# A change to a kernel

A Trainium2 kernel in Tile for eight cores. Each change is traced through the code before it is run; then its result is given, and at the end why.

## The inputs

From the reference program:

~~~python
D_MODEL = 1024
BATCH = 1
SEQ = 1024
DEPTH = 1
PLE_DIM = 256
D_MIX = D_MODEL
GDN_HEADS = 4
GDN_DK = 128
GDN_DV = 128
GDN_QK_W = GDN_HEADS * GDN_DK
GDN_V_W = GDN_HEADS * GDN_DV
GDN_CONV = 4
GDN_CHUNK = 64
CONF_CH = D_MIX - GDN_V_W
CONF_WIDTH = 31
N_GROUPS = 8
EXPERTS_PER_GROUP = 8
N_EXPERTS = N_GROUPS * EXPERTS_PER_GROUP
TOP_K = 2
D_EXPERT = 256
MOE_BLOCK = 128
EPS = 1e-6
IN_COLS = 2 * GDN_QK_W + 2 * GDN_V_W + 2 * GDN_HEADS + 2 * CONF_CH
kernel_name = 'hybrid_gdn_conformer_hmoe_block'
_drawn_inputs = setup_float32
def setup_float32(seed: int = 0) -> dict:
    key = jax.random.key(0)
    ks = jax.random.split(key, 24)
    f32 = jnp.float32
    def nrm(k, shape, scale):
        return jax.random.normal(k, shape, f32) * scale
    def gain(k, shape):
        return 1.0 + 0.05 * jax.random.normal(k, shape, f32)
    dt = jnp.exp(jax.random.uniform(ks[5], (DEPTH, GDN_HEADS), f32, np.log(1e-3), np.log(1e-1)))
    return {
        'x': nrm(ks[0], (BATCH, SEQ, D_MODEL), 1.0),
        'p': nrm(ks[1], (DEPTH, BATCH, SEQ, PLE_DIM), 1.0),
        'g_mix': gain(ks[2], (DEPTH, D_MODEL)),
        'w_in': nrm(ks[3], (DEPTH, D_MODEL, IN_COLS), D_MODEL ** -0.5),
        'w_conv_qkv': nrm(ks[4], (DEPTH, GDN_CONV, 2 * GDN_QK_W + GDN_V_W), GDN_CONV ** -0.5),
        'a_log': jnp.log(jax.random.uniform(ks[6], (DEPTH, GDN_HEADS), f32, 1.0, 16.0)),
        'dt_bias': dt + jnp.log(-jnp.expm1(-dt)),
        'g_gdn_out': gain(ks[7], (DEPTH, GDN_DV)),
        'b_glu': nrm(ks[8], (DEPTH, 2 * CONF_CH), 0.02),
        'w_conv_dw': nrm(ks[9], (DEPTH, CONF_WIDTH, CONF_CH), CONF_WIDTH ** -0.5),
        'b_conv_dw': nrm(ks[10], (DEPTH, CONF_CH), 0.02),
        'ln_conv_g': gain(ks[11], (DEPTH, CONF_CH)),
        'ln_conv_b': nrm(ks[12], (DEPTH, CONF_CH), 0.02),
        'w_out': nrm(ks[13], (DEPTH, D_MIX, D_MODEL), D_MIX ** -0.5),
        'g_moe': gain(ks[14], (DEPTH, D_MODEL)),
        'w_group_router': nrm(ks[15], (DEPTH, D_MODEL, N_GROUPS), D_MODEL ** -0.5),
        'w_expert_router': nrm(ks[16], (DEPTH, D_MODEL, N_EXPERTS), D_MODEL ** -0.5),
        'w_up': nrm(ks[17], (DEPTH, N_EXPERTS, D_MODEL, 2 * D_EXPERT), D_MODEL ** -0.5),
        'w_down': nrm(ks[18], (DEPTH, N_EXPERTS, D_EXPERT, D_MODEL), D_EXPERT ** -0.5),
        'g_ple': gain(ks[19], (DEPTH, D_MODEL)),
        'w_ple_gate': nrm(ks[20], (DEPTH, D_MODEL, D_MODEL), D_MODEL ** -0.5),
        'w_ple_proj': nrm(ks[21], (DEPTH, PLE_DIM, D_MODEL), PLE_DIM ** -0.5),
        'g_final': gain(ks[22], (D_MODEL,)),
    }
def setup_float32(seed=0):
    import zlib
    import numpy as np
    out = dict(_drawn_inputs(seed))
    spreads = {}
    factors = {'b_glu': 3.714, 'ln_conv_b': 4.496, 'g_ple': 6.908}
    for name, (base, spread) in spreads.items():
        noise = np.random.default_rng([zlib.crc32(name.encode()), seed]).standard_normal(out[name].shape)
        drawn = base * np.exp(spread * noise) if base else spread * noise
        out[name] = __import__('jax').numpy.asarray(drawn.astype(out[name].dtype))
    for name, factor in factors.items():
        out[name] = (out[name] * factor).astype(out[name].dtype)
    return out
def setup_inputs():
    return {k: jnp.asarray(v).astype(jnp.bfloat16) for k, v in setup_float32(0).items()}
~~~

## The kernel

This version passes the check below. Parts that the changes do not touch are left out, as marked.

~~~python
import math
import concourse.bass as bass
from concourse import mybir
from concourse.masks import make_identity
from concourse.libnrt import PhysicalAddress, get_dma_mask_from_physical, logical_to_physical_core_id
A = mybir.AluOpType
F = mybir.ActivationFunctionType
X = mybir.AxisListType
f32 = mybir.dt.float32
bf = mybir.dt.bfloat16
u32 = mybir.dt.uint32
ALL = [list(range(8))]
EPS = 1e-6
CAP = 16
def input_shard_spec():
    h4 = ("core_a", "core_b")
    return {
        "w_conv_dw": (None, None, h4),
        "b_conv_dw": (None, h4),
    }
def kernel(tc, ins, outs):
    nc = tc.nc
    out = outs[0]
    V, S, G, T = nc.vector, nc.scalar, nc.gpsimd, nc.tensor
# ... lines 25 to 34 left out
    with P0c as P0, PSc as PS:
        def ps(tag="ps"):
            return PS.tile([128, 512], f32, name=tag, tag=tag, bufs=5 if tag == "ps" else 3)
        def psb(tag="ps"):
            return PS.tile([128, 1024], bf, name=tag + "b", tag=tag, bufs=5 if tag == "ps" else 3)
        def a2a(o, i, pat="R P S F -> S P R F", rep=False):
            with tc.collective(replica_groups=ALL, shared_outs=[o], sems=1) as cc:
                (recv,) = cc.sems
                if rep:
                    inc = cc.remote_dma_broadcast_einops(o, i, remote_sem=recv, repeat=pat)
                else:
                    inc = cc.remote_dma_broadcast_einops(o, i, remote_sem=recv, rearrange=pat)
                cc.wait_inc(recv, inc, acquire=[o])
        t = lambda n, s, d=bf: P0.tile(s, d, name=n)
# ... lines 49 to 72 left out
        q1 = lambda n, s, d=bf: P1.tile(s, d, name=n)
        f2 = lambda n: P1.tile([128, 512], f32, name=n, tag="f2", bufs=4)
        PEc = tc.sbuf_pool(name="pe", bufs=1, side="right")
        PE_ = PEc.__enter__()
        qe = lambda n, s, d=bf: PE_.tile(s, d, name=n)
        wo = q1("wo", [128, 8, 1024])
        xm = PE_.tile([128, 4, 1024], bf, name="xm", tag="xmdw")
# ... lines 80 to 93 left out
        def ldw(b):
            nc.sync.dma_start(out=wi[:, b, :, :], in_=wik[:, :, bass.ds(hd * 128 + cols[b], 128)])
# ... lines 96 to 128 left out
        def ldu(e):
            nc.sync.dma_start(out=wu[:, e], in_=wup[bass.ds(pid * 64 + 8 * e, 8)].rearrange("k p c -> p k c"))
        def sel(o, pat, op, base, cm, fill=0.0):
            G.affine_select(o, o, pattern=pat, compare_op=op, fill=fill, base=base, channel_multiplier=cm)
# ... lines 133 to 157 left out
        jk_ = lambda: P1.tile([128, 1024], bf, name="junk", tag="f2", bufs=4)
        def tr_x(src, P, c0, w):
            pt = psb()
            for k in range(8):
                T.transpose(pt[:, k * 128 : k * 128 + w], src[:, k * 128 : k * 128 + 128], ident[0:P, 0:P])
            V.tensor_tensor(
                n1[:, :, c0 : c0 + w],
                pt[:].rearrange("p (k t) -> p k t", k=8)[:, :, 0:w],
                gA[:, 0:8].unsqueeze(2).broadcast_to([128, 8, w]),
                A.mult,
            )
# ... lines 169 to 178 left out
        R = qe("R", [128, 544], f32)
# ... lines 180 to 219 left out
        kq = q1("kq", [128, 2, 512])
        kT, qT = kq[:, 0, :], kq[:, 1, :]
        vt = q1("vt", [128, 512])
        dq = qe("dq", [128, 12, 128])
        ba = q1("ba", [128, 4, 8], f32)
# ... lines 225 to 228 left out
        gt = P1.tile([128, 2, 4, 128], bf, name="gt", tag="f2", bufs=4)
# ... lines 230 to 233 left out
        LT = q1("LT", [128, 4, 128])
# ... lines 235 to 248 left out
        fz = lambda n: P1.tile([128, 512], f32, name=n, tag="fz", bufs=3)
        wu = t("wu", [128, 8, 8, 512])
        wd = [None]
        def ldu(e):
            nc.sync.dma_start(out=wu[:, e], in_=wup[bass.ds(pid * 64 + 8 * e, 8)].rearrange("k p c -> p k c"))
        def ldd(e):
            nc.sync.dma_start(out=wd[0][:, e], in_=wdn[bass.ds(pid * 16 + 2 * e, 2)].rearrange("k p c -> p k c"))
        def ldue(es, src):
            for e in es:
                G.tensor_copy(wu[0:1, e, 0, 0:1], src)
            for e in es:
                ldu(e)
# ... lines 261 to 265 left out
        AT = q1("AT", [128, 2, 4, 128])
# ... lines 267 to 271 left out
        Yt = q1("Yt", [128, 512])
        zs = q1("zs", [128, 512])
        Sin = q1("Sin", [128, 128])
        o2 = q1("o2", [128, 512])
# ... lines 276 to 283 left out
        with tc.manual_schedule(engines={mybir.EngineType.PE, mybir.EngineType.DVE, mybir.EngineType.Activation}):
            class Fill:
                def __init__(self):
                    self.items, self.pos, self.q, self.done = [], 0, [], set()
                def take(self, n):
                    while self.pos < len(self.items):
                        w, fn = self.items[self.pos]
                        if w and n <= 0:
                            return
                        n -= w
                        self.pos += 1
                        fn()
                def slot(self, n=1):
                    for _ in range(n):
                        if self.q:
                            name, fn = self.q.pop(0)
                            fn()
                            self.done.add(name)
                def need(self, name):
                    while name not in self.done:
                        if self.q:
                            self.slot()
                        else:
                            assert self.pos < len(self.items), name
                            self.take(1)
                def group(self, mms, parts, after=()):
                    def first(fn=mms[0][1]):
                        for x in after:
                            self.need(x)
                        fn()
                    self.items += [(mms[0][0], first)] + mms[1:]
                    self.items.append((0, lambda: self.q.extend(parts)))
            FL = Fill()
            def mm8(b, hf, tile):
                c = slice(272 * hf, 272 * hf + 272)
                def one(k):
                    if k == 0:
                        tile[0] = ps("pf" if b else "ps")
                    T.matmul(tile[0][:, 0:272], lhsT=wi[:, b, k, :], rhs=n1[:, k, c], start=(k == 0), stop=(k == 7))
                return [(1, lambda k=k: one(k)) for k in range(8)]
            def rawev(b, hf, tile):
                c = slice(272 * hf, 272 * hf + 272)
                return lambda: V.tensor_tensor(raw[:, b, c], tile[0][:, 0:272], R[:, c], A.mult)
            pcs = {}
            def conv4m(b, i):
                if i == 0:
                    pcs[b] = ps("pf" if b else "ps")
                db = [1, 0, 2][b]
                T.matmul(pcs[b][:], lhsT=dq[:, 3 * i + db, :], rhs=raw[:, b, 29 + i : 29 + i + 512], start=(i == 0), stop=(i == 3))
            ths = {}
            def conv4t(b):
                ths[b] = f2("th")
                S.activation(ths[b][:], pcs[b][:], F.Tanh, scale=0.5)
            def conv4v(b):
                dst = vt[:] if b == 2 else kq[:, b, :]
                V.scalar_tensor_tensor(dst, ths[b][:], 1.0, pcs[b][:], A.add, A.mult)
            pba = ps("pf")
            pwx = ps()
            def baproj(i):
                for k in range(8):
                    T.matmul(pba[:, 8 * i : 8 * i + 8], lhsT=n1[:, k, 32 + 128 * i : 160 + 128 * i], rhs=wba[:, k, :], start=(k == 0), stop=(k == 7))
            def warm(n, w=512):
                for _ in range(n):
                    T.matmul(pwx[:, 0:w], lhsT=ident[:], rhs=xm[:, 0, 0:w], start=True, stop=True)
            warm(2)
            baproj(0)
            baproj(1)
            pvq = psb()
            T.transpose(pvq[:, 0:20], vA[0:20, :], ident[0:20, 0:20])
            V.tensor_copy(gA[:, 8:20], pvq[:, 8:20])
            for db in (1, 2, 0):
                G.tensor_tensor(
                    dq[:].rearrange("p (i b) c -> p b i c", b=3)[:, db],
                    ident[:].unsqueeze(1).broadcast_to([128, 4, 128]),
                    gA[:, 8:20].rearrange("p (i b) -> p b i", b=3)[:, db].unsqueeze(2).broadcast_to([128, 4, 128]),
                    A.mult,
                )
            tk = [[None], [None]]
            for kind, fn in mm8(0, 0, tk[0]):
                fn()
            baproj(2)
            baproj(3)
            S.activation(al4[:], al4[:], F.Exp)
            S.activation(rs[:], ss[:], F.Ln, bias=epsc[:], scale=1.0 / 1024)
            S.activation(rs[:], rs[:], F.Exp, scale=-0.5)
            for i in range(2):
                S.activation(dR[:, i, :], ident[:], F.Copy, scale=rs[:, i : i + 1])
            V.tensor_tensor(rs[:, 4:5], rs[:, 4:5], jcol[:], A.mult)
            for i in (2, 3):
                V.tensor_scalar(dR[:, i, :], ident[:], rs[:, i : i + 1], None, A.mult)
            V.tensor_scalar(dRh[:], ident[0:32, 0:32], rs[0:32, 4:5], None, A.mult)
            pR, pRh = ps("pf"), ps("pf")
            for i in range(4):
                T.matmul(pR[:, 128 * i : 128 * i + 128], lhsT=onef[:], rhs=dR[:, i, :], start=True, stop=True)
            T.matmul(pRh[:, 0:32], lhsT=onef[0:32, :], rhs=dRh[:], start=True, stop=True)
            V.tensor_copy(sc[:, 20:21], dt4[:, bass.ds(vhd, 1)])
            V.tensor_copy(sc[:, 21:22], al4[:, bass.ds(vhd, 1)])
            V.tensor_tensor(ba[:], pba[:, 0:32].rearrange("p (i c) -> p i c", c=8), rs[:, 0:4].unsqueeze(2).broadcast_to([128, 4, 8]), A.mult)
            V.tensor_scalar(y.unsqueeze(2), ba[:, :, bass.ds(vhd + 4, 1)], sc[:, 20:21], None, A.add)
            V.scalar_tensor_tensor(ay, y, -1.0, y, A.mult, A.max)
            S.activation(ay, ay, F.Exp, scale=-1.0)
            S.activation(ay, ay, F.Ln, bias=1.0)
            S.activation(R[:, 32:544], pR[:], F.Copy)
            S.activation(R[:, 0:32], pRh[:, 0:32], F.Copy)
            S.preload_act_table_set("exp_and_others")
            V.tensor_copy(bet.unsqueeze(2), ba[:, :, bass.ds(vhd, 1)])
            for kind, fn in mm8(0, 1, tk[1]):
                fn()
            V.scalar_tensor_tensor(g, y, 0.0, ay, A.max, A.add)
            V.tensor_scalar(g, g, sc[:, 21:22], -1.0, A.mult, A.mult)
            V.tensor_copy(gb[:, 0], g)
            V.tensor_tensor(gl[:], g, gb[:, 0], A.subtract)
            V.tensor_copy(gb[:, 1], gl[:])
            rawev(0, 0, tk[0])()
            rawev(0, 1, tk[1])()
            S.activation(bet, bet, F.Tanh, scale=0.5)
            for i in range(4):
                V.tensor_scalar(gt[:, 0, i, :], tri[:], g[:, i : i + 1], None, A.mult)
                V.tensor_scalar(gt[:, 1, i, :], tri[:], gl[:, i : i + 1], None, A.mult)
            pg = ps()
            for a in range(2):
                for x_, mk in enumerate((tri[:], sbd[:], hsel[:, 0, :], hsel[:, 1, :])):
                    T.matmul(pg[:, 4 * x_ : 4 * x_ + 4], lhsT=mk, rhs=gb[:, a], start=(a == 0 and x_ == 0), stop=(a == 1 and x_ == 3), skip_group_check=True)
            S.activation(eg, pg[:, 0:16], F.Exp)
            tiles = {n: [None] for n in ("v1", "v0", "g1", "g0", "u1", "u0", "q1", "q0", "z")}
            tg, tu, zt = {}, {}, {}
            def z_one(k):
                if k == 0:
                    tiles["z"][0] = ps("pf")
                T.matmul(tiles["z"][0][:], lhsT=wi[:, 5, k, :], rhs=n1[:, k, 32:544], start=(k == 0), stop=(k == 7))
            def z_a():
                zt["r"] = fz("zr")
                V.tensor_tensor(zt["r"][:], tiles["z"][0][:], R[:, 32:544], A.mult)
            def z_b():
                zt["t"] = fz("tz")
                S.activation(zt["t"][:], zt["r"][:], F.Tanh, scale=0.5)
            def z_c():
                V.scalar_tensor_tensor(zs[:], zt["t"][:], 1.0, zt["r"][:], A.add, A.mult)
            def g_a(hf):
                tg[hf] = fz("tg")
                V.tensor_tensor(tg[hf][:, 0:272], tiles["g%d" % hf][0][:, 0:272], R[:, 272 * hf : 272 * hf + 272], A.mult)
            def g_b(hf):
                S.activation(tg[hf][:, 0:272], tg[hf][:, 0:272], F.Tanh, scale=0.5, bias=bgh)
                G.tensor_scalar(tg[hf][:, 0:272], tg[hf][:, 0:272], 1.0, None, A.add)
            def u_a(hf):
                tu[hf] = fz("tu")
                V.tensor_tensor(tu[hf][:, 0:272], tiles["u%d" % hf][0][:, 0:272], R[:, 272 * hf : 272 * hf + 272], A.mult)
            def u_b(hf):
                c = slice(272 * hf, 272 * hf + 272)
                V.scalar_tensor_tensor(u[:, c], tu[hf][:, 0:272], bu, tg[hf][:, 0:272], A.add, A.mult)
                if hf == 0:
                    V.tensor_scalar(u[:, 0:32], u[:, 0:32], jcol[:], None, A.mult)
            def u_c(hf):
                lo, hi = (272, 544) if hf else (2, 272)
                for b in range(2):
                    V.tensor_copy(u2[0:64, b, lo:hi], u[64 * b : 64 * b + 64, lo:hi])
                    l1 = max(lo, 3)
                    V.tensor_copy(u2[64:128, b, l1 - 1 : hi - 1], u[64 * b : 64 * b + 64, l1:hi])
            pcv = [None]
            def tap(g_):
                if g_ == 0:
                    pcv[0] = ps("pf")
                for b in range(2):
                    T.matmul(pcv[0][64 * b : 64 * b + 64, :], lhsT=dw2[:, b, g_, :], rhs=u2[:, b, 2 + 2 * g_ : 514 + 2 * g_], start=(g_ == 0), stop=(g_ == 15), tile_position=(0, 64 * b))
            FL.group(mm8(2, 1, tiles["v1"]), [("v1", rawev(2, 1, tiles["v1"]))])
            FL.group(mm8(2, 0, tiles["v0"]), [("v0", rawev(2, 0, tiles["v0"]))])
            FL.group(mm8(4, 1, tiles["g1"]), [("g1", lambda: g_a(1))], ["v1"])
            FL.group([(2, lambda i=i: conv4m(2, i)) for i in range(4)], [("c2", lambda: conv4t(2)), ("vt", lambda: conv4v(2))], ["v0"])
            FL.group(mm8(3, 1, tiles["u1"]), [("u1", lambda: u_a(1)), ("gb1", lambda: g_b(1))], ["g1"])
            FL.group(mm8(1, 1, tiles["q1"]), [("q1", rawev(1, 1, tiles["q1"])), ("ub1", lambda: u_b(1))], ["vt"])
            FL.group(mm8(1, 0, tiles["q0"]), [("q0", rawev(1, 0, tiles["q0"])), ("uc1", lambda: u_c(1))], ["u1"])
            FL.group([(2, lambda k=k: z_one(k)) for k in range(3)], [], ["q1"])
            FL.group([(2, lambda i=i: conv4m(1, i)) for i in range(4)], [("c1", lambda: conv4t(1)), ("qT", lambda: conv4v(1))], ["q0"])
            FL.group([(2, lambda k=k: z_one(k)) for k in range(3, 8)], [("z", z_a), ("zb", z_b)], [])
            FL.group(mm8(4, 0, tiles["g0"]), [("g0", lambda: g_a(0)), ("gb0", lambda: g_b(0)), ("zs", z_c)], ["qT"])
            FL.group(mm8(3, 0, tiles["u0"]), [("u0", lambda: u_a(0)), ("ub0", lambda: u_b(0)), ("u2", lambda: u_c(0))], ["z"])
            FL.group([(2, lambda g_=g_: tap(g_)) for g_ in range(16)], [], ["u2"])
            FL.take(3)
            for i in range(4):
                conv4m(0, i)
            FL.take(5)
            conv4t(0)
            V.tensor_scalar(bet, bet, 0.5, 0.5, A.mult, A.add)
            pD = ps()
            for i in range(4):
                T.matmul(pD[:, 128 * i : 128 * i + 128], lhsT=kst[:], rhs=gt[:, 0, i, :], start=True, stop=False)
                T.matmul(pD[:, 128 * i : 128 * i + 128], lhsT=kst[:], rhs=gt[:, 1, i, :], start=False, stop=False)
                T.matmul(pD[:, 128 * i : 128 * i + 128], lhsT=ident[:], rhs=neg[:], start=False, stop=True)
            FL.take(3)
            FL.slot()
            conv4v(0)
            S.activation(Dm[:], pD[:], F.Exp)
            def vkv(i):
                S.activation(vk[:, i, 0:128], ptv[:, 128 * i : 128 * i + 128], F.Copy, scale=sq[:, i : i + 1])
            k2 = P1.tile([128, 512], bf, name="k2", tag="kq2")
            V.tensor_tensor(k2[:], kT, kT, A.mult)
            pG = ps()
            for i in range(4):
                T.matmul(pG[:, 128 * i : 128 * i + 128], lhsT=kT[:, 128 * i : 128 * i + 128], rhs=kT[:, 128 * i : 128 * i + 128], start=True, stop=True)
            ptk = psb("pf")
            for i in range(4):
                T.transpose(ptk[:, 128 * i : 128 * i + 128], kT[:, 128 * i : 128 * i + 128], ident[:])
            k4 = ptk[:, 0:512].rearrange("p (i c) -> p i c", i=4)
            V.tensor_scalar(ngc, eg[:, 0:4], -1.0, None, A.mult)
            for i in range(4):
                S.activation(vk[:, i, 128:256], k4[:, i, :], F.Copy, scale=ngc[:, i : i + 1])
            for i in range(4):
                S.activation(kd[64:128, 1, i, :], k4[64:128, i, :], F.Copy, scale=eg[64:128, 4 + i : 5 + i])
            pk = ps()
            FL.take(1)
            for i in range(4):
                T.matmul(pk[:, i : i + 1], lhsT=k2[:, 128 * i : 128 * i + 128], rhs=ones[:, 0:1], start=True, stop=True)
            V.tensor_scalar(sk, pk[:, 0:4], 4 * EPS, None, A.add)
            V.reciprocal(br2, sk)
            V.tensor_tensor(br2, br2, bet, A.mult)
            G.tensor_tensor(sq, sk, phalf[:, 0:4], A.pow)
            lmb = lambda li, n: lm[:, li, :].unsqueeze(1).broadcast_to([128, n, 128])
            for gp in range(2):
                r = slice(2 * gp, 2 * gp + 2)
                for i in (2 * gp, 2 * gp + 1):
                    V.scalar_tensor_tensor(LT[:, i, :], pG[:, 128 * i : 128 * i + 128], br2[:, i : i + 1], Dm3[:, i, :], A.mult, A.mult)
                V.tensor_tensor(Mb[:, 0, r], LT[:, r], lmb(0, 2), A.mult)
                V.tensor_tensor(Um[:, r], ident[:].unsqueeze(1).broadcast_to([128, 2, 128]), Mb[:, 0, r], A.subtract)
            V.tensor_tensor(Mb[:, 1], LT[:], lmb(1, 4), A.mult)
            FL.need("v0")
            V.tensor_tensor(kd[0:64, 0], k4[0:64], eg[0:64, 4:8].unsqueeze(2).broadcast_to([64, 4, 128]), A.mult)
            for li in range(2, 6):
                G.tensor_tensor(Mb[:, li], LT[:], lm[:, li, :].unsqueeze(1).broadcast_to([128, 4, 128]), A.mult)
            G.tensor_tensor(dg[:], ident[:].unsqueeze(1).broadcast_to([128, 8, 128]), eg[:, 8:16].unsqueeze(2).broadcast_to([128, 8, 128]), A.mult)
            dE = P1.tile([128, 4, 128], bf, name="dE", tag="kq2")
            G.tensor_tensor(dE[:], ident[:].unsqueeze(1).broadcast_to([128, 4, 128]), eg[:, 0:4].unsqueeze(2).broadcast_to([128, 4, 128]), A.mult)
            dwu = PE_.tile([128, 4096], bf, name="dwu", tag="xmdw")
            dw2 = dwu[:, 0:2048].rearrange("p (b g c) -> p b g c", b=2, g=16)
            u2 = dwu[:, 2048:3136].rearrange("p (b t) -> p b t", b=2)
            def Um0T(gp):
                r = slice(2 * gp, 2 * gp + 2)
                pt0 = psb()
                for i in (2 * gp, 2 * gp + 1):
                    T.transpose(pt0[:, 128 * (i % 2) : 128 * (i % 2) + 128], Um[:, i, :], ident[:])
                S.activation(Tm[:, r].rearrange("p i c -> p (i c)"), pt0[:, 0:256], F.Copy)
            pTs = {}
            def lvP(li, gp):
                r = slice(2 * gp, 2 * gp + 2)
                pP = ps()
                for ii in range(2):
                    i = 2 * gp + ii
                    T.matmul(pP[:, 128 * ii : 128 * ii + 128], lhsT=Mb[:, li, i, :], rhs=Tm[:, i, :], start=True, stop=True)
                S.activation(nP[:, r, :].rearrange("p i c -> p (i c)"), pP[:, 0:256], F.Copy, scale=-1.0)
                if li < 5:
                    pTs[gp] = ps()
                    for ii in range(2):
                        T.matmul(pTs[gp][:, 128 * ii : 128 * ii + 128], lhsT=ident[:], rhs=Tm[:, 2 * gp + ii, :], start=(ii == 0), stop=False, skip_group_check=True)
            def lvT(li, gp):
                r = slice(2 * gp, 2 * gp + 2)
                if li < 5:
                    for ii in range(2):
                        i = 2 * gp + ii
                        T.matmul(pTs[gp][:, 128 * ii : 128 * ii + 128], lhsT=Um[:, i, :], rhs=nP[:, i, :], start=False, stop=(ii == 1), skip_group_check=True)
                pX = ps()
                for ii in range(2):
                    i = 2 * gp + ii
                    T.matmul(pX[:, 128 * ii : 128 * ii + 128], lhsT=nP[:, i, :], rhs=Um[:, i, :], start=True, stop=True)
                if li < 5:
                    S.activation(Tm[:, r, :].rearrange("p i c -> p (i c)"), pTs[gp][:, 0:256], F.Copy)
                V.tensor_tensor(Um[:, r, :], pX[:, 0:256].rearrange("p (i c) -> p i c", i=2), Um[:, r, :], A.add)
            FL.take(7)
            Um0T(0)
            FL.take(1)
            Um0T(1)
            for li in range(1, 6):
                lvP(li, 0)
                lvP(li, 1)
                FL.take(1)
                if li == 5:
                    for i in range(4):
                        vkv(i)
                lvT(li, 0)
                lvT(li, 1)
                FL.slot([0, 1, 1, 2, 2, 2][li])
                if li < 5:
                    FL.take(2)
                if li == 1:
                    FL.need("v0")
                    pvb = psb("pf")
                    T.transpose(pvb[:, 0:28], vB[0:28, :], ident[0:28, 0:28])
                    T.transpose(pvb[:, 64:96], vC[:], ident[0:32, 0:32])
                    V.tensor_copy(vT[:], pvb[:, 0:24])
                    V.tensor_copy(vB2[:], pvb[:, 24:28])
                    V.tensor_copy(vCT[:], pvb[:, 64:96])
                    V.tensor_scalar(vT[:, 16:24], vT[:, 16:24], 0.5, None, A.mult)
                    V.tensor_scalar(vB2[:, 3:4], vB2[:, 3:4], 0.5, None, A.mult)
                    for hf in range(2):
                        G.tensor_tensor(
                            dwu[:, 1024 * hf : 1024 * hf + 1024].rearrange("p (a c) -> p a c", a=16),
                            sel4[:].unsqueeze(1).broadcast_to([128, 16, 64]),
                            vCT[:, 16 * hf : 16 * hf + 16].unsqueeze(2).broadcast_to([128, 16, 64]),
                            A.mult,
                        )
                    G.memset(u2[64:128, :, 543:544], 0.0)
                if li == 4:
                    FL.need("vt")
                    ptv = psb("pf")
                    for i in range(4):
                        T.transpose(ptv[:, 128 * i : 128 * i + 128], vt[:, 128 * i : 128 * i + 128], ident[:])
            def mk_uw(gp):
                for i in (2 * gp, 2 * gp + 1):
                    pU = ps()
                    T.matmul(pU[:, 0:256], lhsT=Um[:, i, :], rhs=vk[:, i, :], start=True, stop=True)
                    if i % 2:
                        S.activation(uw[:, i, :], pU[:, 0:256], F.Copy, scale=br2[:, i : i + 1])
                    else:
                        V.tensor_scalar(uw[:, i, :], pU[:, 0:256], br2[:, i : i + 1], None, A.mult)
            def mk_AT(gp):
                for h in (1, 0):
                    pA = ps()
                    T.matmul(pA[:, 0:256], lhsT=ident[:], rhs=dg[:, 4 * h + 2 * gp : 4 * h + 2 * gp + 2, :], start=True, stop=False, skip_group_check=True)
                    for m in range(2):
                        i = 2 * gp + m
                        T.matmul(pA[:, 128 * m : 128 * m + 128], lhsT=uw[:, i, 128:256], rhs=kd[:, h, i, :], start=False, stop=(m == 1), skip_group_check=True)
                    dst = AT[:, h, 2 * gp : 2 * gp + 2, :].rearrange("p i c -> p (i c)")
                    if h:
                        V.tensor_copy(dst, pA[:, 0:256])
                    else:
                        S.activation(dst, pA[:, 0:256], F.Copy)
            pks = {}
            def kdm(n):
                i, h = n // 2, n % 2
                pks[n] = ps()
                T.matmul(pks[n][:, 0:128], lhsT=kd[:, h, i, :], rhs=uw[:, i, 0:128], start=True, stop=(n == 0))
            def xfm(n):
                i, h = n // 2, n % 2
                pX1 = ps()
                T.matmul(pX1[:, 0:128], lhsT=AT[:, h, i, :], rhs=Xf[:, n, :], start=True, stop=True)
                S.activation(Xf[:, n + 1, :], pX1[:, 0:128], F.Copy)
            mk_uw(0)
            FL.take(1)
            mk_uw(1)
            FL.take(3)
            kdm(0)
            S.activation(Xp[:, 1, :], pks[0][:, 0:128], F.Copy)
            mk_AT(0)
            kdm(1)
            mk_AT(1)
            q2 = P1.tile([128, 512], bf, name="q2", tag="kq2")
            for n in range(1, 8):
                i, h = n // 2, n % 2
                T.matmul(pks[n][:, 0:128], lhsT=AT[:, h, i, :], rhs=Xp[:, n, :], start=False, stop=True)
                S.activation(Xp[:, n + 1, :], pks[n][:, 0:128], F.Copy)
                if n < 7:
                    kdm(n + 1)
                xfm(n - 1)
                FL.slot([0, 2, 1, 2, 2, 2, 1, 1][n])
                if n == 2:
                    pE = ps("pf")
                    T.matmul(pE[:], lhsT=ones[:], rhs=dE[:].rearrange("p i c -> p (i c)"), start=True, stop=True)
                    egb = f2("egb")
                    V.tensor_copy(egb[:], pE[:])
                else:
                    FL.take(3)
            inc0 = cc.remote_dma_broadcast_einops(Sall[:], Xp[:, 8, :], remote_sem=cc.sems[0], repeat="R P F -> S P R F")
            cc.wait_inc(cc.sems[0], inc0, acquire=[Sall[:]])
            ldue([2, 3, 4], Xp[0:1, 8, 0:1])
            FL.need("qT")
            G.tensor_tensor(Qd[:], qT, egb[:], A.mult)
            G.tensor_tensor(q2[:], qT, qT, A.mult)
            FL.need("z")
            pGq = ps()
            for i in range(4):
                T.matmul(pGq[:, 128 * i : 128 * i + 128], lhsT=kT[:, 128 * i : 128 * i + 128], rhs=qT[:, 128 * i : 128 * i + 128], start=True, stop=True)
            V.tensor_tensor(qkT[:].rearrange("p i c -> p (i c)"), pGq[:], Dm[:], A.mult)
            FL.need("zs")
            S.preload_act_table_set("natural_log_exp_and_others")
            pQ = ps()
            for i in range(4):
                T.matmul(pQ[:, 128 * i : 128 * i + 128], lhsT=uw[:, i, 128:256], rhs=qkT[:, i, :], start=True, stop=True)
            V.tensor_tensor(Qe[:], Qd[:], pQ[:], A.add)
            po_ = ps()
            for i in range(4):
                T.matmul(po_[:, 128 * i : 128 * i + 128], lhsT=uw[:, i, 0:128], rhs=qkT[:, i, :], start=(i == 0), stop=False, skip_group_check=True)
            FL.take(8)
            pY = ps()
            for n in range(8):
                T.matmul(pY[:, 64 * n : 64 * n + 64], lhsT=Xf[:, n, :], rhs=Qe[:, 64 * n : 64 * n + 64], start=True, stop=True)
            S.activation(Yt[:], pY[:], F.Copy)
            for n in range(8):
                T.matmul(po_[:, 64 * n : 64 * n + 64], lhsT=Xp[:, n, :], rhs=Qe[:, 64 * n : 64 * n + 64], start=False, stop=False, skip_group_check=True)
            pM = ps()
            T.matmul(pM[:], lhsT=e128[:], rhs=q2[:], start=True, stop=False)
            FL.slot(2)
            V.tensor_scalar(Sin[:], Sall[:, bass.ds(vsl, 1), :].rearrange("p a b -> p (a b)"), jcol[:], None, A.mult)
            T.matmul(po_[:], lhsT=Sin[:], rhs=Yt[:], start=False, stop=True, skip_group_check=True)
            S.activation(o2[:], po_[:], F.Square)
            FL.need("u2")
            V.scalar_tensor_tensor(oz[:], po_[:], ggo, zs[:], A.mult, A.mult)
            FL.take(6)
            T.matmul(pM[:], lhsT=o128[:], rhs=o2[:], start=False, stop=True)
            FL.take(99)
            fr = f2("fr")
            S.activation(fr[:], pM[:], F.Ln, bias=eps2c[:])
            S.activation(frb[:], fr[:], F.Exp, scale=-0.5)
            S.preload_act_table_set("exp_and_others")
            yg = q1("yg", [128, 8, 64])
            V.tensor_tensor(yg[:].rearrange("p a b -> p (a b)"), oz[:], frb[:], A.mult)
            inc1 = cc.remote_dma_broadcast_einops(mixg[:], yg[:], remote_sem=cc.sems[2], rearrange="R P S F -> S P R F")
            V.tensor_scalar(cT[:].rearrange("p a b -> p (a b)"), pcv[0][:], 0.5, bcv, A.mult, A.add)
            inc2 = cc.remote_dma_broadcast_einops(mixc[:], cT[:], remote_sem=cc.sems[1], rearrange="R P S F -> S P R F")
            phs = [ps("pf"), ps("pf")]
            for n in range(2):
                T.matmul(phs[n][:], lhsT=ident[:], rhs=xo[:, 512 * n : 512 * n + 512], start=True, stop=False)
            cc.wait_inc(cc.sems[2], inc1, acquire=[mixg[:]])
            for n in range(2):
                for h in range(4):
                    T.matmul(phs[n][:], lhsT=mixg[:, 2 * h : 2 * h + 2, :], rhs=wo[:, h, 512 * n : 512 * n + 512], start=False, stop=False)
            cc.wait_inc(cc.sems[1], inc2, acquire=[mixc[:]])
            pww = ps()
            c2 = q1("c2", [128, 512])
            mc = mixc[:].rearrange("p a b -> p (a b)")
            V.tensor_tensor(c2[:], mc, mc, A.mult)
            pS = ps("pf")
            for a, src in ((0, mc), (1, c2[:])):
                for h in range(4):
                    T.matmul(pS[:, 128 + a : 129 + a], lhsT=src[:, 128 * h : 128 * h + 128], rhs=oc[:, 0:1], start=(h == 0), stop=(h == 3))
                if a == 0:
                    for h in range(4):
                        T.matmul(pS[:, 0:128], lhsT=oc[:], rhs=mc[:, 128 * h : 128 * h + 128], start=(h == 0), stop=(h == 3))
            lt_ = P1.tile([128, 512], f32, name="lt", tag="fz", bufs=3)
            mu, v1, dl = lt_[:, 0:128], lt_[:, 130:131], lt_[:, 256:384]
            V.tensor_scalar(v1, pS[:, 128:129], pS[:, 128:129], None, A.mult)
            V.tensor_tensor(v1, pS[:, 129:130], v1, A.subtract)
            V.tensor_scalar(v1, v1, 0.0, EPS, A.max, A.add)
            G.tensor_tensor(v1, v1, mhalf[:, 0:1], A.pow)
            V.tensor_copy(mu, pS[:, 0:128])
            cnb_ = P1.tile([128, 512], f32, name="cnb", tag="fz", bufs=3)
            cnb = cnb_[:].rearrange("p (i c) -> p i c", i=4)
            cn_ = P1.tile([128, 512], f32, name="cn", tag="fz", bufs=3)
            cn = cn_[:].rearrange("p (i c) -> p i c", i=4)
            V.tensor_tensor(cn, mc.rearrange("p (h c) -> p h c", h=4), mu.unsqueeze(1).broadcast_to([128, 4, 128]), A.subtract)
            S.activation(dl, ident[:], F.Copy, scale=v1)
            for _ in range(5):
                T.matmul(pww[:], lhsT=ident[:], rhs=wo[:, 0, 0:512], start=True, stop=True)
            pS2 = ps("pf")
            T.matmul(pS2[:, 0:128], lhsT=onef[:], rhs=dl, start=True, stop=True)
            tl_ = P1.tile([128, 512], f32, name="tl", tag="f2", bufs=4)
            tl = tl_[:].rearrange("p (i c) -> p i c", i=4)
            yc = q1("yc", [128, 4, 128])
            def ln_a(h):
                V.scalar_tensor_tensor(cn[:, h, :], cn[:, h, :], vT[:, 16 + h : 17 + h], pS2[:, 0:128], A.mult, A.mult)
                S.activation(tl[:, h, :], cn[:, h, :], F.Tanh, bias=vT[:, 20 + h : 21 + h])
            def ln_b(h):
                (G if h < 2 else V).tensor_scalar(cnb[:, h, :], cn[:, h, :], vT[:, 20 + h : 21 + h], None, A.add)
            def ln_c(h):
                V.scalar_tensor_tensor(yc[:, h, :], tl[:, h, :], 1.0, cnb[:, h, :], A.add, A.mult)
                for n in range(2):
                    T.matmul(phs[n][:], lhsT=yc[:, h, :], rhs=wo[:, 4 + h, 512 * n : 512 * n + 512], start=False, stop=(h == 3))
            for _ in range(5):
                T.matmul(pww[:], lhsT=ident[:], rhs=wo[:, 0, 0:512], start=True, stop=True)
            for fn, h in ((ln_a, 0), (ln_b, 0), (ln_a, 1), (ln_b, 1), (ln_a, 2), (ln_a, 3), (ln_b, 2), (ln_c, 0), (ln_b, 3), (ln_c, 1), (ln_c, 2), (ln_c, 3)):
                fn(h)
        exc.__exit__(None, None, None)
        PEc.__exit__(None, None, None)
        PWc = tc.sbuf_pool(name="pw", bufs=1, side="right", reuse_waits="tile")
        PW = PWc.__enter__()
        wd[0] = PW.tile([128, 8, 2, 1024], bf, name="wd")
        G.tensor_copy(wd[0][0:1, 0:4, 0, 0:1], cT[0:1, 0:4, 0:1])
        G.tensor_copy(wu[0:1, 5:7, 0, 0:1], cT[0:1, 0:2, 0:1])
        for l, e in ((ldd, 0), (ldd, 1), (ldd, 2), (ldd, 3), (ldu, 5), (ldu, 6)):
            l(e)
        P1c.__exit__(None, None, None)
        with tc.sbuf_pool(name="p2", bufs=1, reuse_waits="tile") as P2:
            q2_ = lambda n, s, d=bf: P2.tile(s, d, name=n)
            st = q2_("st", [128, 24], f32)
            jk = q2_("jk", [128, 512])
            hb = P2.tile([128, 1024], bf, name="hb", tag="hb")
            hT = P2.tile([128, 8, 128], bf, name="hT", tag="hT")
            def tr_h(src, dst, gv):
                for hf in range(2):
                    pt = psb()
                    for kk in range(4):
                        k = 4 * hf + kk
                        T.transpose(pt[:, 128 * kk : 128 * kk + 128], src[:, 128 * k : 128 * k + 128], ident[:])
                    if hf:
                        V.tensor_tensor(dst[:, 4:8, :], pt[:, 0:512].rearrange("p (k t) -> p k t", k=4), gv[:, 4:8].unsqueeze(2).broadcast_to([128, 4, 128]), A.mult)
                    else:
                        for k in range(4):
                            S.activation(dst[:, k, :], pt[:, 128 * k : 128 * k + 128], F.Copy, scale=gv[:, k : k + 1])
            rst_ = st[:, 2:3]
            xr = P2.tile([128, 1024], bf, name="xr", tag="xrof")
            lg = q2_("lg", [128, 72], f32)
            m8 = q2_("m8", [128, 16], f32)
            i8 = q2_("i8", [128, 16], u32)
            eq2 = q2_("eq2", [128, 2, 8])
            goh = q2_("goh", [128, 8])
            pr = q2_("pr", [128, 8, 8], f32)
            ing = q2_("ing", [128, 8], f32)
            M12 = q2_("M12", [128, 2, 64])
            Mm = q2_("Mm", [128, 64])
            ps_ = q2_("ps_", [128, 64])
            O = q2_("O", [128, 4, 8, 2, 16])
            def build_O(q, E=V):
                src = ps_[:].rearrange("p (c i) -> p c i", c=8)[:, :, 2 * q : 2 * q + 2]
                for ii in range(2):
                    r = E.tensor_tensor(O[:, q, :, ii, :], src[:, :, ii].unsqueeze(2).broadcast_to([128, 8, 16]), iob[:].unsqueeze(1).broadcast_to([128, 8, 16]), A.is_equal)
                return r
            mreg = tc.manual_schedule(engines={mybir.EngineType.PE})
            mreg.__enter__()
            S.activation(hb[:, 0:512], phs[0][:], F.Copy)
            V.tensor_copy(hb[:, 512:1024], phs[1][:])
            hg = P2.tile([128, 1024], f32, name="hg", tag="hg")
            for n in range(2):
                G.tensor_tensor(hg[:, 512 * n : 512 * n + 512], hb[:, 512 * n : 512 * n + 512], gmr[:, 512 * n : 512 * n + 512], A.mult)
            with tc.high_priority():
                tr_h(hb, hT, gmoe)
            S.activation(jk[:], hb[:, 0:512], F.Square, accum_out=st[:, 0:1])
            V.scalar_tensor_tensor(xr[:, 0:512], hb[:, 512:1024], 1.0, hb[:, 512:1024], A.mult, A.mult, accum_out=st[:, 1:2])
            V.tensor_tensor(rst_, st[:, 0:1], st[:, 1:2], A.add)
            V.tensor_scalar(rst_, rst_, 1.0 / 1024, EPS, A.mult, A.add)
            G.tensor_tensor(rst_, rst_, mhalf[:, 0:1], A.pow)
            for n in range(2):
                S.activation(hs[:, 512 * n : 512 * n + 512], phs[n][:], F.Copy)
            pl = ps()
            for k in range(8):
# ... lines 805 to 844 left out
            Xr = [None] + [q2_("Xr%d" % q, [128, 8, 8, 32]) for q in (1, 2, 3)]
            xin = lambda e, k: Xe[e][:, :, k, :] if e < 2 else Xr[e // 2][:, :, k, (e % 2) * 16 : (e % 2) * 16 + 16]
            acts = {}
            def up(e):
                pu = ps()
                for m in (0, 1, 2, 3):
                    for k in range(8):
                        T.matmul(pu[:, 128 * m : 128 * m + 128], lhsT=wu[:, e, k, 128 * m : 128 * m + 128], rhs=xin(e, k), start=(k == 0), stop=(k == 7))
                ta = P2.tile([128, 256], f32, name="ta", tag="ta", bufs=2)
                S.activation(ta[:], pu[:, 0:256], F.Tanh, scale=0.5)
                V.scalar_tensor_tensor(ta[:], ta[:], 1.0, pu[:, 0:256], A.add, A.mult)
                act = P2.tile([128, 2, 128], bf, name="act", tag="act", bufs=2)
                r = V.tensor_tensor(act[:].rearrange("p a b -> p (a b)"), ta[:], pu[:, 256:512], A.mult)
                acts[e] = act
                return r
            with tc.collective(replica_groups=ALL, shared_outs=[r[:] for r in Xe + Xr[1:]], sems=5) as cc:
                incs = []
                def xsend(o, i):
                    incs.append(cc.remote_dma_broadcast_einops(o.rearrange("p r k f -> p r (k f)"), i.rearrange("p r k f -> p r (k f)"), remote_sem=cc.sems[len(incs)], rearrange="R P S F -> S P R F"))
                Xs = P2.tile([128, 2, 8, 8, 16], bf, name="Xs0", tag="xs", bufs=4)
# ... lines 865 to 878 left out
                for q in range(1, 4):
# ... lines 880 to 882 left out
                    Xs = P2.tile([128, 8, 8, 32], bf, name="Xs%d" % q, tag="xs", bufs=4)
# ... lines 884 to 908 left out
            Yrs = [P2.tile([128, 2, 1024], bf, name="Yr%d" % a, tag="yr", bufs=4) for a in range(4)]
            def down(e):
                pc, ee = divmod(e, 2)
                if ee == 0:
                    Yps[pc] = P2.tile([128, 2, 1024], bf, name="Yp", tag="xs", bufs=4)
# ... lines 914 to 926 left out
            def rwait(k):
                ccr.wait_inc(ccr.sems[k], rinc[k], acquire=[Yrs[k][:]] if k < 3 else [Yrs[3][:, k - 3, :]])
            def comb(pc, ns=(0, 1)):
                for n in ns:
                    for ee in range(2):
                        e = 2 * pc + ee
                        T.matmul(pc2[n][:], lhsT=Gm[:, e, :], rhs=Yrs[pc][:, ee, 512 * n : 512 * n + 512], start=(e == 0), stop=(e == 7))
            def overflow():
                nmax = nc.values_load(cmi[0:1, 0:1], min_val=0, max_val=256)
                with tc.If(nmax > CAP):
                    wuF = [P2.tile([128, 4, 512], bf, name="wuF%d" % a, tag="xs", bufs=4) for a in range(2)]
                    wdF = P2.tile([128, 2, 1024], bf, name="wdF", tag="xs", bufs=4)
                    wx = P2.tile([128, 2048], bf, name="wx", tag="xs", bufs=4)
                    xT = wx[:, 0:1024].rearrange("p (k t) -> p k t", k=8)
                    aF = wx[:, 1024:1280].rearrange("p (k t) -> p k t", k=2)
                    tF = P2.tile([128, 256], f32, name="tF", tag="ta", bufs=2)
                    fo = P2.tile([128, 256], f32, name="fo", tag="ta", bufs=2)
# ... lines 944 to 986 left out
            def gates():
# ... lines 988 to 1006 left out
                OG = P2.tile([128, 8, 8, 16], bf, name="OG", tag="hb2")
# ... lines 1008 to 1051 left out
            hb2 = P2.tile([128, 1024], bf, name="hb2", tag="hb2")
            hT2 = P2.tile([128, 8, 128], bf, name="hT2", tag="hT")
            with tc.high_priority():
# ... lines 1055 to 1061 left out
                tq = P2.tile([128, 1024], bf, name="tq", tag="hb")
# ... lines 1063 to 1088 left out
            of = P2.tile([128, 1024], bf, name="of", tag="xrof")
            oa = [P2.tile([128, 8, 256], bf, name="oa%d" % n, tag="xs", bufs=4) for n in range(4)]
# ... lines 1091 to 1118 left out
~~~

## The check

Each version is built for the chip and then run in the instruction-level simulator with its race detector on. The run must end, and the outputs must be finite and agree with the reference within bounds. A version can fail by a data race, a semaphore race, a deadlock, NaN or inf, wrong values, a read of memory that it has not written, or a refusal by the build. The simulator fills memory that was never written with NaN and refuses most reads of bytes that still belong to an earlier tile. Tile gives a tile its slot at its first write; tiles of one tag take their slots in the order in which the code first writes them, while other ready work may be reordered; a deadlock over slots is found when the kernel is built.

## Change 1, to the kernel above

~~~diff
--- before.py
+++ after.py
@@ -449,14 +449,14 @@
             FL.group(mm8(2, 0, tiles["v0"]), [("v0", rawev(2, 0, tiles["v0"]))])
             FL.group(mm8(4, 1, tiles["g1"]), [("g1", lambda: g_a(1))], ["v1"])
             FL.group([(2, lambda i=i: conv4m(2, i)) for i in range(4)], [("c2", lambda: conv4t(2)), ("vt", lambda: conv4v(2))], ["v0"])
-            FL.group(mm8(3, 1, tiles["u1"]), [("u1", lambda: u_a(1)), ("gb1", lambda: g_b(1))], ["g1"])
-            FL.group(mm8(1, 1, tiles["q1"]), [("q1", rawev(1, 1, tiles["q1"])), ("ub1", lambda: u_b(1))], ["vt"])
-            FL.group(mm8(1, 0, tiles["q0"]), [("q0", rawev(1, 0, tiles["q0"])), ("uc1", lambda: u_c(1))], ["u1"])
+            FL.group(mm8(1, 1, tiles["q1"]), [("q1", rawev(1, 1, tiles["q1"]))], ["g1"])
+            FL.group(mm8(1, 0, tiles["q0"]), [("q0", rawev(1, 0, tiles["q0"])), ("gb1", lambda: g_b(1))], ["vt"])
             FL.group([(2, lambda k=k: z_one(k)) for k in range(3)], [], ["q1"])
             FL.group([(2, lambda i=i: conv4m(1, i)) for i in range(4)], [("c1", lambda: conv4t(1)), ("qT", lambda: conv4v(1))], ["q0"])
             FL.group([(2, lambda k=k: z_one(k)) for k in range(3, 8)], [("z", z_a), ("zb", z_b)], [])
-            FL.group(mm8(4, 0, tiles["g0"]), [("g0", lambda: g_a(0)), ("gb0", lambda: g_b(0)), ("zs", z_c)], ["qT"])
-            FL.group(mm8(3, 0, tiles["u0"]), [("u0", lambda: u_a(0)), ("ub0", lambda: u_b(0)), ("u2", lambda: u_c(0))], ["z"])
+            FL.group(mm8(3, 1, tiles["u1"]), [("u1", lambda: u_a(1)), ("ub1", lambda: u_b(1)), ("uc1", lambda: u_c(1))], ["qT"])
+            FL.group(mm8(4, 0, tiles["g0"]), [("g0", lambda: g_a(0)), ("gb0", lambda: g_b(0)), ("zs", z_c)], ["z"])
+            FL.group(mm8(3, 0, tiles["u0"]), [("u0", lambda: u_a(0)), ("ub0", lambda: u_b(0)), ("u2", lambda: u_c(0))], ["u1"])
             FL.group([(2, lambda g_=g_: tap(g_)) for g_ in range(16)], [], ["u2"])
             FL.take(3)
             for i in range(4):
~~~

### Trace

1. The diff, hunk by hunk; there is one hunk, in the `FL.group` list.
 - The group `mm8(3, 1, tiles["u1"])` moves from after the `c2`/`vt` group to after the `z`/`zb` group. Its gate changes from `["g1"]` to `["qT"]`. Its parts become `u1`, `ub1`, `uc1`.
 - The q1 group keeps only `rawev(1, 1)`, gated by `g1`.
 - The q0 group drops `uc1`, gains `gb1`, and is gated by `vt`.
 - The g0 group is now gated by `z`, the u0 group by `u1`.
 - Touched: PSUM tag "pf" (3 buffers), SBUF tag "fz" (3 buffers), `u`, `u2`, and the order of PE, DVE, Activation and GpSimd work. No shape, index or explicit semaphore changes.

2. Do the new gates resolve? `Fill.group` adds a first matmul that calls `need` on each gate, and the parts enter `q` after the group's last item. New queue order: v1, v0, g1, c2, vt, q1, q0, gb1, c1, qT, z, zb, u1, ub1, uc1, g0, gb0, zs, u0, ub0, u2. At u1's first matmul, `qT` is queued already, since the conv4m(1) group is earlier. At g0's first matmul, `z` is queued or done. At u0's, `u1` is queued. `need` pops in FIFO order, so no gate asks for a later name, and `assert self.pos < len(self.items), name` does not fire.

3. Do PSUM "pf" tiles run out? The z accumulator opens at `z_one(0)` and closes at `z_a`. Meanwhile `pcs[1]` opens and is freed by `conv4v(1)`, which u1's gate `["qT"]` forces before u1's tile is written. When the g0 tile opens, `z` has been popped, so z's bank is released by an earlier DVE instruction. The u0 tile follows `u1`. At most the z tile, `pcs[1]` and one more are open among the filler groups. The temporaries `ptk`, `pvb`, `ptv`, `pE` also use "pf", and their readers are issued near them. Nothing here shows a wait that a later instruction must meet.

4. Are `u2` and `u` still written before use? `u_b(1)` writes `u[:, 272:544]` and `u_c(1)` copies it next. `u_c` uses `u2` from `dwu`, and the `G.memset(u2[64:128, :, 543:544], 0.0)` covers column 543 alone, where `u_c(1)` stops at 542. `tap` is gated by `u2`, which is behind `uc1`. The operands are those of the earlier version. This closes.

5. Does the "fz" tag hold with three slots? `fz = lambda n: P1.tile([128, 512], f32, name=n, tag="fz", bufs=3)` serves `tg`, `tu`, `zr` and `tz` alike.
 Old first-write order: tg1, tu1, zr, tz, tg0, tu0. There `ub1` read tg1 and tu1 for the last time before `z_a`, so zr, tz and tg0 had three slots; `zs` freed zr and tz before tu0.
 New first-write order from the queue: tg1 (`g_a(1)`), zr (`z_a`), tz (`z_b`), tu1 (`u_a(1)`), tg0, tu0.
 - `g1`: tg1 takes slot 1. `gb1` rewrites it in place by Tanh and by the GpSimd add; its last reader is `u_b(1)`.
 - `z`: zr takes slot 2. Its last reader is `z_c`, named `zs`.
 - `zb`: tz takes slot 3. Its last reader is `z_c` too.
 - `u1`: tu1 needs a fourth slot.

6. Can any of the three be released before `u_a(1)`? 
 - tg1 is released after `V.scalar_tensor_tensor(u[:, c], tu[hf][:, 0:272], bu, tg[hf][:, 0:272], A.add, A.mult)`, which itself reads tu1. Tile tu1 is not written until it has a slot, so this is a cycle by data alone.
 - zr and tz are released after `z_c`, a DVE instruction placed in the queue after `u1`, `ub1`, `uc1`, `g0`, `gb0`.

7. Could `z_c` be moved ahead of `u_a(1)`, since it needs only zr and tz? The block is `tc.manual_schedule(engines={PE, DVE, Activation})`, so DVE keeps the written order, and both `u_a` and `z_c` are `V.` instructions. `slot` pops strictly with `self.q.pop(0)`, and no other line calls `z_c`. `FL.need("zs")` itself pops u1 first. So `u_a(1)` waits for a slot that only DVE instructions behind it free. The deadlock does not depend on timing or on how many `take` steps fall where.

8. Remaining places: `gb1` runs after `g1` and before `ub1`, so its data order holds. The later "fz" tiles lt, cnb and cn come after all of this and are never reached. The left-out bodies (`down`, `gates`, `overflow` among them) use other tags in the printed lines and do not bear on this.

9. Weighing: one fault is found and it is certain on every schedule: tu1 is the fourth live tile of a three-slot tag, and its releases all sit behind its first write on DVE. Slots are assigned when the kernel is built, so the cycle should be reported there, before any simulated value exists. The forecast is a deadlock found at build.

Verdict before the run: it deadlocks (chance of passing: 3 in 100).

### Result

The version deadlocked.

~~~text
concourse.bass_interp.DeadlockException: Deadlock detected!
Tile tu_907 (needed by I-908, InstTensorTensor from kernel.py::430) is waiting for a slot of tag 'fz' of pool 'p1' (bufs=3); all of that tag's slots are held by tg_622, tz_896, zr_888.
If the tiles on a line above must be live at the same time, raise bufs= for their tag or give some of them another tag.
Core 0, ins I-909, InstTensorScalarPtr from kernel.py::433 deadlocked waiting for instruction I-908, InstTensorTensor from kernel.py::430 to complete in instruction I-909
Core 0, ins I-910, InstTensorCopy from kernel.py::439 deadlocked waiting for instruction I-909, InstTensorScalarPtr from kernel.py::433 to complete in instruction I-910
Core 0, ins I-911, InstTensorCopy from kernel.py::441 deadlocked waiting for instruction I-909, InstTensorScalarPtr from kernel.py::433 to complete in instruction I-911
Core 0, ins I-911, InstTensorCopy from kernel.py::441 deadlocked waiting for instruction I-910, InstTensorCopy from kernel.py::439 to start in instruction I-911
Core 0, ins I-912, InstTensorCopy from kernel.py::439 deadlocked waiting for instruction I-909, InstTensorScalarPtr from kernel.py::433 to complete in instruction I-912
Core 0, ins I-912, InstTensorCopy from kernel.py::439 deadlocked waiting for instruction I-911, InstTensorCopy from kernel.py::441 to start in instruction I-912
Core 0, ins I-913, InstTensorCopy from kernel.py::441 deadlocked waiting for instruction I-909, InstTensorScalarPtr from kernel.py::433 to complete in instruction I-913
Core 0, ins I-913, InstTensorCopy from kernel.py::441 deadlocked waiting for instruction I-912, InstTensorCopy from kernel.py::439 to start in instruction I-913
Core 0, ins I-924, InstTensorTensor from kernel.py::424 deadlocked waiting for instruction I-908, InstTensorTensor from kernel.py::430 to start in instruction I-924
Core 0, ins I-924, InstTensorTensor from kernel.py::424
~~~

## Trying a fix

Steps 5 to 7 found it: `tu_907` waits in I-908, line 430 (`u_a`), for an `fz` slot held by `tg_622`, `tz_896`, `zr_888`. I-924, line 424, is `z_c`, the release of two. The printed message is cut there. `z_c` must precede `u_a(1)`.

~~~diff
--- before.py
+++ after.py
@@ -454,7 +454,7 @@
             FL.group([(2, lambda k=k: z_one(k)) for k in range(3)], [], ["q1"])
             FL.group([(2, lambda i=i: conv4m(1, i)) for i in range(4)], [("c1", lambda: conv4t(1)), ("qT", lambda: conv4v(1))], ["q0"])
-            FL.group([(2, lambda k=k: z_one(k)) for k in range(3, 8)], [("z", z_a), ("zb", z_b)], [])
+            FL.group([(2, lambda k=k: z_one(k)) for k in range(3, 8)], [("z", z_a), ("zb", z_b), ("zs", z_c)], [])
             FL.group(mm8(3, 1, tiles["u1"]), [("u1", lambda: u_a(1)), ("ub1", lambda: u_b(1)), ("uc1", lambda: u_c(1))], ["qT"])
-            FL.group(mm8(4, 0, tiles["g0"]), [("g0", lambda: g_a(0)), ("gb0", lambda: g_b(0)), ("zs", z_c)], ["z"])
+            FL.group(mm8(4, 0, tiles["g0"]), [("g0", lambda: g_a(0)), ("gb0", lambda: g_b(0))], ["z"])
             FL.group(mm8(3, 0, tiles["u0"]), [("u0", lambda: u_a(0)), ("ub0", lambda: u_b(0)), ("u2", lambda: u_c(0))], ["u1"])
             FL.group([(2, lambda g_=g_: tap(g_)) for g_ in range(16)], [], ["u2"])
@@ -652,5 +652,5 @@
                 T.matmul(pGq[:, 128 * i : 128 * i + 128], lhsT=kT[:, 128 * i : 128 * i + 128], rhs=qT[:, 128 * i : 128 * i + 128], start=True, stop=True)
             V.tensor_tensor(qkT[:].rearrange("p i c -> p (i c)"), pGq[:], Dm[:], A.mult)
-            FL.need("zs")
+            FL.need("gb0")
             S.preload_act_table_set("natural_log_exp_and_others")
             pQ = ps()
~~~

With `z_c` queued behind `z_b`, zr and tz end before tu1 and tg0 are written, and `u_b(1)` frees tg1 and tu1 before tu0: at most three live. `FL.need("gb0")` keeps every Tanh of the g0 group ahead of the table preload, as `zs` did. The "pf" tiles stay within three by the replayed queue. A later fault hidden by this deadlock is the remaining risk, and a small one. Chance of passing: 89 in 100.

The patched version passed the check.

The run confirms that the build and the check pass with `z_c` before `u_a(1)`; the patched version was not run on a chip. One reading in the try is false: "I-924, line 424, is `z_c`". Line 424 is the multiply in `g_a`, so I-924 is `g_a(0)` and releases neither zr nor tz; the printed part of the message does not reach `z_c`, whose place behind `gb0` comes from the queue. The patch cures the fault; in it DVE reaches `u_a(1)` only after `z_c`, which waits for the Tanh of `z_b`. `FL.need("gb0")` was not tested alone.

## Why change 1 failed

A tile needs a free slot of its tag at its first write. That rule is Tile's and appears in the message; the number of slots and the order come from the code. Before the change, `ub1` stood in q1's parts, ahead of `z_a`, so the first tg and tu had been read for the last time before zr was written.

On a chip. The build stops while the instructions are being ordered, so no program exists and nothing reaches a chip.

The trace in hindsight. The forecast was right. Steps 5 to 7 decided it and hold: the order of first writes against three slots, then the release of each holder. `self.q.pop(0)` takes the parts out of the queue in order, and "zs" is the entry that calls `z_c`, so the claim of certainty stands. The "pf" count in step 3 was not tested by the first run, since the build stopped; the patched version keeps the moved groups and passed, so no "pf" deadlock lay behind this one there. Step 8 set aside left-out bodies without resting on them.

To carry over. When a change reorders parts that share a rotating tag, list the tag's first writes in the new order and, at each write beyond `bufs`, check that the last use of some holder can finish without waiting for that write, whether by data or by the kept order of an engine.
